# A change to a kernel

A Trainium2 kernel in raw Bass. Each change is traced through the code before it is run; then its result is given, and at the end why.

## The inputs

From the reference program:

~~~python
D_MODEL = 1024
BATCH = 1
SEQ = 256
DEPTH = 1
PLE_DIM = 256
HEAD_DIM = 64
A_Q_HEADS = 8
A_KV_HEADS = 2
A_GROUP = A_Q_HEADS // A_KV_HEADS
A_WINDOW = 128
B_HEADS = 8
B_PATTERNS = ((128, 1), (512, 4), (2048, 16))
N_HEADS_TOTAL = A_Q_HEADS + B_HEADS
A_Q = A_Q_HEADS * HEAD_DIM
A_KV = A_KV_HEADS * HEAD_DIM
B_W = B_HEADS * HEAD_DIM
D_IN = A_Q + 2 * A_KV + 3 * B_W
D_MIX = A_Q + B_W
D_FF = 2816
NUM_BUCKETS = 32
MAX_DISTANCE = 2048
BLOCK = 128
EPS = 1e-6
NEG_INF = -1e30
DEPTH_2 = 2
CTX_LEN = 256
GRID_W = 64
N_HEADS = 8
N_KV_HEADS = 2
KV_GROUP = N_HEADS // N_KV_HEADS
HEAD_DIM_2 = 128
ATTN_WIDTH = N_HEADS * HEAD_DIM_2
KV_WIDTH = N_KV_HEADS * HEAD_DIM_2
ROPE_AXIS_DIM = HEAD_DIM_2 // 2
ROPE_THETA = 10000.0
Q_BLOCK = 128
HYENA_WIDTH = D_MODEL // 2
HYENA_PROJ = 3 * HYENA_WIDTH
SHORT_CONV = 3
FILTER_EMB = 33
FILTER_BANDS = (FILTER_EMB - 1) // 2
FILTER_HIDDEN = 64
FILTER_OUT_GAIN = 0.05
DECAY_TARGET = 1e-2
FAST_DECAY_PCT = 0.3
SLOW_DECAY_PCT = 1.5
def setup_inputs(seed=0):
    out = dict(first_inputs(seed))
    for name, value in second_inputs(seed + 1).items():
        if name != "x":
            out[name + "_2"] = value
    return out
def setup_inputs(seed=0):
    import zlib
    import numpy as np
    out = dict(_drawn_inputs(seed))
    spreads = {}
    factors = {'sinks': 8.0,
     'ffn2_post_g': 3.675,
     'ple_pre_g': 4.846,
     'ctx_2': 3.844,
     'b_mod_2': 4.042,
     'q_norm_2': 8.0,
     'k_norm_2': 8.0,
     'conv_b_2': 8.0,
     'filt_freq_2': 3.848}
    for name, (base, spread) in spreads.items():
        noise = np.random.default_rng([zlib.crc32(name.encode()), seed]).standard_normal(out[name].shape)
        drawn = base * np.exp(spread * noise) if base else spread * noise
        out[name] = jnp.asarray(drawn.astype(out[name].dtype))
    for name, factor in factors.items():
        out[name] = (out[name] * factor).astype(out[name].dtype)
    return out
~~~

## The kernel

This version passes the check below. Parts that the changes do not touch are left out, as marked.

~~~python
from contextlib import ExitStack
import numpy as np
import concourse.bass as bass
from concourse import mybir
F32 = mybir.dt.float32
F32R = mybir.dt.float32r
ALU = mybir.AluOpType
ACT = mybir.ActivationFunctionType
AX = mybir.AxisListType
P = 128
D = 1024
KT = D // P
TX = 256
TB = 2 * TX
# ... lines 15 to 18 left out
RING = 3
AHEAD = 2
# ... lines 21 to 24 left out
HW = 512
HT = HW // P
FH = 64
FE = 33
CTILES = TB // P
MAGIC = 12582912.0
TWO_PI_HI = 6.28125
TWO_PI_LO = 2.0 * np.pi - 6.28125
PI_IN = 3.1415925
# ... lines 34 to 39 left out
def shape_tables():
# ... lines 41 to 56 left out
    row = np.repeat(np.arange(TX // 64, dtype=np.float32), 64)
# ... lines 58 to 67 left out
    lin = np.linspace(0.0, 1.0, TX, dtype=np.float32)[:, None]
# ... lines 69 to 87 left out
def param_rows():
# ... lines 89 to 96 left out
    at, used = {}, []
    for g, names in enumerate(tiles):
        row = 0
# ... lines 100 to 104 left out
PAR_AT, PAR_USED = param_rows()
# ... lines 106 to 110 left out
FIRST, TOTAL = {}, 0
for _name, _n in STAGES:
    FIRST[_name] = TOTAL
# ... lines 114 to 116 left out
MODC = 24
MODS = 2 * MODC
# ... lines 119 to 128 left out
def lin(i, step, const):
    return const if i is None else i * step + const
def steps(eng, stage, body, tail=0):
# ... lines 132 to 138 stand in the diff
    if turns:
        with eng.Fori(0, turns) as i:
            for u in range(3):
                body(i, head + u, c0 + head + u)
    for j in range(n - tail, n):
        body(None, j, c0 + j)
def two_blocks_kernel(nc, d):
    with ExitStack() as ctx:
        sems = {}
        def S(name):
            if name not in sems:
                sems[name] = ctx.enter_context(nc.semaphore(name))
            return sems[name]
        K = 1024
# ... lines 153 to 155 left out
        def at(name, shape, off, dt=F32):
            assert off + 4 * int(np.prod(shape[1:])) <= slab, name
            return nc.alloc_sbuf_tensor_at(name, shape, dt, offset=base + off)
# ... lines 159 to 170 left out
        DFT = at("DFT", [P, 2, 2, TB], 120 * K)
        IDFT = at("IDFT", [P, CTILES, TX], 128 * K)
        KR = at("KR", [P, 2, 2, TX], 132 * K)
        KIZ = at("KIZ", [P, 2, 2, TX], 136 * K)
        KRX = at("KRX", [P, 2, TX], 140 * K)
        ROT = at("ROT", [P, P], 142 * K)
        HHI, HLO = at("HHI", [P, HT, TB], 120 * K, F32R), at("HLO", [P, HT, TB], 132 * K, F32R)
        A = 144 * K
# ... lines 179 to 184 left out
        SQ1, SQ2 = at("SQ1", [P, KT, TX], A), at("SQ2", [P, KT, TB], A)
# ... lines 186 to 189 left out
        KS = at("KS", [P, TX], A + 23 * K)
        SB1 = [at(f"SB1{i}", [P, 4, TX], A + (24 + 6 * i) * K) for i in range(2)]
        SB0 = [at(f"SB0{i}", [P, 4, P], A + (28 + 6 * i) * K) for i in range(2)]
        PT1 = [at(f"PT1{i}", [P, 4, 3 * P], A + (36 + 6 * i) * K) for i in range(2)]
        QKV = at("QKV", [P, 12, TB], A)
        VT2 = at("VT2", [P, 8, P], A + 24 * K)
        HSQ = at("HSQ", [P, 2, TB], 192 * K)
        PB = at("PB", [P, 2, 2, TB], A + 32 * K)
        PT2 = at("PT2", [P, 2, 4, TX], A + 40 * K)
        BR = at("BR", [P, 2, TX], 196 * K)
# ... lines 200 to 207 stand in the diff
        YS = at("YS", [P, 2, CTILES, TX], A + 32 * K)
        VTT = at("VTT", [P, 2, HW], 124 * K)
        A2HI, A2LO = at("A2HI", [P, KT, TB], A + 16 * K, F32R), at("A2LO", [P, KT, TB], A + 32 * K, F32R)
        MG = at("MG", [P, KT, TB], A)
        YF, OUTS = at("YF", [P, KT, TX], A + 16 * K), at("OUTS", [P, 2, D], A + 24 * K)
# ... lines 213 to 218 left out
        PAR = at("PAR", [P, 4, P], 202 * K)
# ... lines 220 to 233 left out
        PS = ctx.enter_context(nc.psum_tensor("PS", [P, 8, 512], F32))
        bias_rows = nc.dram_tensor("bias_rows", (16, 384), F32).ap()
        def par(name, first=0, n=1):
            g, row, rows = PAR_AT[name]
            return PAR[:, g, row + first:row + first + n]
# ... lines 239 to 242 left out
        def ring1(j):
            return PS[:, 4 + j % 3, :].rearrange("p (t n) -> p t n", t=2)
# ... lines 245 to 251 stand in the diff
        def acc(m, n):
            return PS[:, m, :] if n == TB else PS[:, m // 2, m % 2 * TX:m % 2 * TX + TX]
        def acc_ready(eng, stage, inst, m, n):
# ... lines 255 to 261 stand in the diff
            return PS[:, STAT_BANK[n_norm], 0:P * t]
        def load_rows(eng, name):
            g, row, rows = PAR_AT[name]
            src = d[name]
            dims = " ".join("abc"[:len(src.shape)])
            flat = src.rearrange(f"{dims} -> ({dims})") if len(src.shape) > 1 else src
            width = FH if g == 3 else P
            eng.dma_start(GS[row:row + rows, g, 0:width], flat.rearrange("(r n) -> r n", n=width)).then_inc(S(f"in_par{g}"), 16)
        block = ctx.enter_context(nc.Block())
        @block.sync
        def _(sp):
            def load(i, c, src, dst, half=lambda ap, t: ap[:, t * (ap.shape[1] // 2):(t + 1) * (ap.shape[1] // 2), :]):
                if c >= RING:
                    sp.wait_ge(S("lo_done"), lin(i, 3, c - RING + 1))
                for t in range(2):
                    sp.dma_start(half(dst(RAW[:, c % RING, :]), t), half(src, t)).then_inc(S(f"raw{c % RING}"), 16)
            def cols(w, n_first, k=KT, width=2 * P):
                return w.rearrange("(k p) n -> p k n", p=P)[:, :, bass.ds(n_first, width)]
            def by_k(k):
                return lambda r: r.rearrange("p (k n) -> p k n", k=k)
            def mod_load(t):
                if mod_slot(t) >= 5 and mod_turns(t) == 1:
                    sp.wait_ge(S("pe_done"), FIRST["b1_out"])
# ... lines 285 to 292 left out
                src = d["w_mod_2"][layer][P * k:P * k + P, 2048 * r:2048 * r + 2048]
                sp.dma_start(MRAW[mod_slot(t)][:, :, :], src.rearrange("p (b n) -> p b n", b=4)).then_inc(S(f"mod_raw{mod_slot(t)}"), 16)
            def gate_up(stage, w, layer=None):
                view = w.rearrange("(k p) (t n) -> p k t n", p=P, t=2)
                def body(i, j, c):
                    if c == 1:
                        sp.wait_ge(S("in_par0"), 16 * sum(at[0] == 0 for at in PAR_AT.values()))
                    load(i, c, view[:, :, :, bass.ds(lin(i, 3 * P, j * P), P)],
                         lambda r: r.rearrange("p (k t n) -> p k t n", k=KT, t=2), lambda ap, t: ap[:, :, t, :])
                    if layer == 0 and i is None and j == 1:
                        sp.dma_start(PST[:, :, :], d["p"][0, 0].rearrange("(t p) n -> p t n", p=P)).then_inc(S("in_p"), 16)
                        sp.dma_start(CS[:, :, :], d["ctx_2"][0].rearrange("(t p) n -> p t n", p=P)).then_inc(S("in_ctx"), 16)
                    if layer == 0 and j >= 6:
                        if j < 9:
                            mod_load(j - 6)
                        elif j >= 11:
                            mod_load(j - 8)
                    if layer == 1 and j == 0:
                        for t in range(31, 36):
                            mod_load(t)
                    if layer == 1 and 7 <= j < 19:
                        mod_load(j + 29)
                if layer is None:
                    steps(sp, stage, body)
                else:
                    for j in range(FT):
                        body(None, j, FIRST[stage] + j)
            def down(stage, w):
                view = w.rearrange("(k p) n -> p k n", p=P)
                def body(i, j, c):
# ... lines 323 to 344 stand in the diff
            down("ffn1_dn", d["ffn1_w_down"][0])
            plain("b1_in", d["w_in"][0])
# ... lines 347 to 352 left out
            down("ffn2_dn", d["ffn2_w_down"][0])
            load(None, FIRST["ple_proj"], d["w_ple_proj"][0].rearrange("(k p) n -> p k n", p=P), by_k(2))
# ... lines 355 to 383 left out
        def _(pool):
# ... lines 385 to 405 left out
            for b in range(2):
                src = bass.AP(tensor=bias_rows.tensor, offset=8 * b * 384, ap=[[1, P], [384, 8], [1, TX]])
                pool.dma_start(BIAS[b][:, :, :], src).then_inc(S("bias_in"), 16)
            def x_update(u):
                for k in range(KT):
                    pool.wait_ge(S("xt"), KT * u + k + 1)
                    pool.tensor_tensor(X[:, k, 0:TX], X[:, k, 0:TX], TU[:, k, :], ALU.add).then_inc(S("xu"), 1)
# ... lines 413 to 427 left out
            x_update(2)
            add_squares(3, 6)
# ... lines 430 to 436 stand in the diff
                        .then_inc(S("h_cos"), 1)
                if layer == 0:
                    ctx_over_rms(1)
        @block.scalar
        def _(act):
            def split_w(i, c):
                if c >= TOTAL:
                    return
                act.wait_ge(S(f"raw{c % RING}"), lin(i, 32, 32 * (c // RING + 1)))
                if c >= RING:
                    act.wait_ge(S("pe_done"), lin(i, 3, c - RING + 1))
                act.activation(WHI[:, c % RING, :], RAW[:, c % RING, :], ACT.Copy).then_inc(S("hi_done"), 1)
            def split_h(i, inst, stage, j, hb, shi, n):
                act.wait_ge(S("h"), lin(i, 6, FT * inst + 2 * j + 2))
                if j >= RING:
                    act.wait_ge(S("pe_done"), lin(i, 3, FIRST[stage] + j - RING + 1))
                act.activation(shi[:, j % RING, :, 0:n], hb[:, bass.ds(lin(i, 6, 2 * j), 2), 0:n], ACT.Copy)\
                   .then_inc(S("hs_hi"), 1)
            def first_hidden(inst, hb, shi, n):
                for j in range(AHEAD):
                    split_h(None, inst, None, j, hb, shi, n)
# ... lines 458 to 463 stand in the diff
                    if i is not None or j + AHEAD < FT // 2:
# ... lines 465 to 470 stand in the diff
                act.activation(RT[:, 0:P * t], stat_row(n_norm, t), ACT.Sqrt, scale=1.0 / D, bias=EPSC[:, 0:1])\
                   .then_inc(S("n_std"), 1)
            def squares(src, dst, ready, ks=range(KT)):
                for k in ks:
                    ready(k)
                    act.activation(dst(k), src(k), ACT.Square).then_inc(S("n_sq"), 1)
            def gained(name, ready):
# ... lines 478 to 480 left out
                for k in range(0, KT, 4):
                    act.activation(SQ1[:, k:k + 4, :], X[:, k:k + 4, 0:TX], ACT.Square).then_inc(S("n_sq"), 4)
            def silus1(stage, inst, pre):
                def body(i, j, c):
                    if i is None and j == FT - 1:
                        first_hidden(inst, HB1, SHI1, TX)
                    split_w(i, c + AHEAD)
                    if i is None and j == 0:
                        norm_std(pre, 2)
                    act.wait_ge(S("gu"), lin(i, 3, FT * inst + j + 1))
                    act.activation(GU[:, j % RING, 0, :], GU[:, j % RING, 0, :], ACT.Silu).then_inc(S("sil"), 1)
                    if inst == 0 and i is None and j == 0:
                        act.wait_ge(S("p_ev"), 1)
                        act.activation(PHI[:, :, :], P32[:, :, :], ACT.Copy).then_inc(S("p_hi"), 1)
# ... lines 495 to 510 left out
            for inst, (pre, post) in enumerate(((0, 1), (4, 5))):
# ... lines 512 to 532 left out
                for g in range(4):
                    s = g % 2
                    act.wait_ge(S("a_nm"), g + 1)
                    for b in range(8):
                        src = SB1[s][:, b, :] if b < 4 else SB0[s][:, b - 4, :]
# ... lines 538 to 549 left out
                act.wait_ge(S("mod_used"), 31)
                for part in range(2):
                    for j in (range(3), range(3, 4))[part]:
                        split_w(None, FIRST["b1_out"] + j + AHEAD)
                    squares(lambda k: FB[:, k, :], lambda k: SQ1[:, k, :], lambda k: act.wait_ge(S("f_ev"), k // 2 + 1),
# ... lines 555 to 576 stand in the diff
            def modulated(n_norm, inst, which, shift, t, ready, squared=0):
                n = P * t
                squares(lambda k: X[:, k, 0:n], lambda k: SQ2[:, k, 0:n], ready, range(squared, KT))
                if t == 4:
                    act.wait_ge(S("n_ss"), n_norm + 1)
                    for g, sem in ((0, "n_stdx"), (TX, "n_std")):
                        act.activation(RT[:, g:g + TX], stat_row(n_norm, t)[:, g:g + TX], ACT.Sqrt, scale=1.0 / D,
                                       bias=EPSC[:, 0:1]).then_inc(S(sem), 1)
                else:
                    norm_std(n_norm, t)
# ... lines 587 to 600 left out
            def ctx_hi(inst, k):
                act.wait_ge(S("xmc"), KT * inst + k + 1)
                act.activation(AHI2[:, k, TX:TB], SQ2[:, k, TX:TB], ACT.Copy).then_inc(S("ctx_hi"), 1)
            for layer in range(2):
# ... lines 605 to 610 left out
                for q in range(6):
                    n = TB if layer == 0 or q >= 4 else TX
                    c = FIRST[f"qkv{layer}"] + q
# ... lines 614 to 628 stand in the diff
                    act.wait_ge(S("h_ss"), 5 * layer + pair + 1)
# ... lines 630 to 632 left out
                for q in range(6):
# ... lines 634 to 639 left out
                    split_w(None, c + AHEAD)
                    act.wait_ge(S("pe_done"), c + 1)
                    for t in range(2):
                        m = 2 * q + t
# ... lines 644 to 651 stand in the diff
                        act.wait_ge(S("h_ss"), 5 * layer + 1)
# ... lines 653 to 658 left out
                for grp in range(nt // TX):
# ... lines 660 to 663 left out
                    act.activation(VTT[:, :, :], PS[:, 0:2, :], ACT.Copy).then_inc(S("y_vt"), 1)
                units = [(0, h) for h in range(NH2)] + ([(1, h) for h in range(NH2)] if layer == 0 else [])
                u0 = 2 * NH2 * layer
                def exps(u):
# ... lines 668 to 670 left out
                    for t in range(2):
                        src = PS[:, 2 * s + t, :] if grp == 0 else PS[:, 2 * s, TX * t:TX * t + TX]
# ... lines 673 to 696 left out
                for j in range(2):
# ... lines 698 to 701 left out
                    src = PS[:, 4 * j:4 * j + 4, 0:nt]
# ... lines 703 to 747 left out
        def _(dve):
            def split_w(i, c):
                if c >= TOTAL:
                    return
                dve.wait_ge(S("hi_done"), lin(i, 3, c + 1))
                dve.tensor_tensor(WLO[:, c % RING, :], RAW[:, c % RING, :], WHI[:, c % RING, :].bitcast(F32), ALU.subtract)\
                   .then_inc(S("lo_done"), 1)
# ... lines 755 to 758 left out
            def first_hidden(inst, hb, shi, slo, n):
                for j in range(AHEAD):
                    split_h(None, inst, j, hb, shi, slo, n)
            def mod_columns():
                g, row, _ = PAR_AT["b_mod_2"]
                rows = PS[:, 5, :].rearrange("p (c b x) -> p b c x", c=4, b=4)
                dve.wait_ge(S("mod_tr"), 1)
                for layer in range(2):
                    bias = PAR[:, g, row + 48 * layer:row + 48 * layer + 48].rearrange("p (r b c) -> p r b c", r=3, b=4)
                    mods = MOD[:, layer, :, :].rearrange("p (r b c) v -> p r b c v", r=3, b=4)
                    for r in range(3):
# ... lines 770 to 780 stand in the diff
            def norm_row(n_norm, t):
                dve.wait_ge(S("n_std"), n_norm + 1)
# ... lines 783 to 790 left out
            def branch(src, gain, inst=None, name=None):
                for k in range(KT):
                    dve.scalar_tensor_tensor(out=TU[:, k, :], in0=src(k), scalar=gain(k), in1=RT[:, 0:TX],
                                             op0=ALU.mult, op1=ALU.mult).then_inc(S("xt"), 1)
# ... lines 795 to 830 left out
            for inst, (pre, post) in enumerate(((0, 1), (4, 5))):
# ... lines 832 to 853 left out
                if inst == 1:
                    dve.wait_ge(S("mod_ev"), 12)
                    for layer, w in ((0, 0), (0, 1), (1, 0), (1, 1)):
                        first, name = ((8, "norm_mix_2"), (32, "norm_ffn_2"))[w]
# ... lines 858 to 865 left out
                def z_tiles(i, j, c):
# ... lines 867 to 873 left out
                    g, row, _ = PAR_AT["b_in"]
# ... lines 875 to 941 left out
                for j in range(4):
                    c = FIRST["b1_out"] + j
                    split_w(None, c + AHEAD)
                    dve.wait_ge(S("pe_done"), c + 1)
                    dve.tensor_tensor(FB[:, 2 * j:2 * j + 2, :], ring1(j), over_tokens(par("b_out", 2 * j, 2), TX), ALU.add)\
                       .then_inc(S("f_ev"), 1)
                norm_row(3, 2)
                dve.wait_ge(S("f_ev"), 4)
                branch(lambda k: FB[:, k, :], lambda k: par("attn_post_g", k), 3, "ffn2_pre_g")
            split_w(None, FIRST["ple_proj"] + AHEAD)
            def embedded(j):
                dve.wait_ge(S("pg_sig"), j + 1)
                dve.tensor_tensor(FB[:, 2 * j:2 * j + 2, :], PG[:, 2 * j:2 * j + 2, :], projected(j), ALU.mult).then_inc(S("f_ev"), 1)
# ... lines 955 to 964 stand in the diff
                dve.tensor_tensor(GU[:, j % RING, :, :], ringp(j), over_tiles(RT[:, 0:TX], 2), ALU.mult).then_inc(S("pg"), 1)
# ... lines 966 to 969 left out
            dve.wait_ge(S("f_ev"), 8)
            branch(lambda k: FB[:, k, :], lambda k: par("ple_post_g", k))
            split_w(None, FIRST["ple_gate"] + 3 + AHEAD)
            def modulated(n_norm, inst, a_inst, which, shift, t):
# ... lines 974 to 985 left out
                for k in range(KT):
                    dve.scalar_tensor_tensor(out=SQ2[:, k, 0:TX], in0=X[:, k, 0:TX], scalar=GM[:, layer, which, k, 0:1],
                                             in1=RT[:, 0:TX], op0=ALU.mult, op1=ALU.mult).then_inc(S("xm"), 1)
                    if k == 6 and halves == 2:
                        dve.wait_ge(S("n_std"), n_norm + 1)
# ... lines 991 to 1001 left out
                       .then_inc(S("ctx_lo"), 1)
# ... lines 1003 to 1037 stand in the diff
                    dve.wait_ge(S("h_std"), 2 * layer + 1)
                    for kv in range(2):
# ... lines 1040 to 1054 left out
                for q in range(6):
# ... lines 1056 to 1061 left out
                    for t in range(2):
# ... lines 1063 to 1066 left out
                        dve.scalar_tensor_tensor(out=y3[:, :, 1:TX], in0=u3[:, :, 0:TX - 1], scalar=par("conv_w_2", 36 * layer + m),
                                                 in1=y3[:, :, 1:TX], op0=ALU.mult, op1=ALU.add).then_inc(S("hy_taps"), 1)
                        dve.wait_ge(S("hy_taps"), 24 * layer + 2 * m + 1)
                        dve.scalar_tensor_tensor(out=y3[:, :, 0:TX - 1], in0=u3[:, :, 1:TX],
                                                 scalar=par("conv_w_2", 36 * layer + 24 + m), in1=y3[:, :, 0:TX - 1],
                                                 op0=ALU.mult, op1=ALU.add).then_inc(S("hy_taps"), 1)
                        if m >= 8:
# ... lines 1074 to 1081 stand in the diff
                rotated(4, 6)
                tq = nt // P
# ... lines 1084 to 1088 left out
                def maxima(u):
# ... lines 1090 to 1092 left out
                    src = PS[:, 2 * s:2 * s + 2, :] if grp == 0 else PS[:, 2 * s, :].rearrange("p (t n) -> p t n", t=2)
                    dve.tensor_reduce(NM[:, s, 2:4], src, AX.X, ALU.max, negate=True).then_inc(S("b_nm"), 1)
# ... lines 1095 to 1241 left out
        def _(pe):
# ... lines 1243 to 1251 left out
            def by_columns(i, c, outs, hi, lo, n, k_tiles=KT, width=2 * P, ready=None, between=None):
                chunk_ready(i, c)
                if ready:
# ... lines 1255 to 1260 left out
                    last.then_inc(S("pe_done"), 1)
# ... lines 1262 to 1267 left out
                last.then_inc(S("pe_done"), 1)
            def by_halves(c, outs, hi, lo, x_lo, ctx_lo):
                chunk_ready(None, c)
                for half, (sem, before) in enumerate((x_lo, ctx_lo)):
                    g = slice(TX * half, TX * half + TX)
                    for k in range(KT):
                        pe.wait_ge(S(sem), before + k + 1)
                        for t, out in enumerate(outs):
# ... lines 1276 to 1281 stand in the diff
                def body(i, j, c):
                    chunk_ready(i, c)
                    pe.wait_ge(S("hs_lo"), lin(i, 3, FT // 2 * inst + j + 1))
                    end = i is None and j == FT // 2 - 1
                    for m in range(KT):
                        for kk in range(2):
                            start = i is None and j == 0 and kk == 0 and (n == TB or m % 2 == 0)
                            last = product(acc(m, n), *weights(c, m, kk, D), shi[:, j % RING, kk, 0:n],
# ... lines 1290 to 1302 stand in the diff
                for q in range(4):
                    last = pe.transpose(PS[:, 5, q * P:q * P + P], MROW[:, q * P:q * P + P], IDENT[:, :])
                last.then_inc(S("mod_tr"), 1)
            def modulation(*ts):
                for t in ts:
# ... lines 1308 to 1313 left out
                    last.then_inc(S("mod_used"), 1)
            def n_stat(n_norm):
                return 4 if n_norm in (8, 9, 10) else 2
            def norm_sums(n_norm, t, src, ks=range(KT)):
                for k in ks:
                    pe.wait_ge(S("n_sq"), KT * n_norm + k + 1)
                    last = pe.matmul(stat_row(n_norm, t), ONES[:, :], src[:, k, 0:P * t], start=k == 0, stop=k == KT - 1)
                    if k == KT - 1:
                        last.then_inc(S("n_ss"), 1)
            def norm_sum_added(count, n_norm):
                pe.wait_ge(S("n_pre"), 3 * count + 3)
                pe.matmul(stat_row(n_norm, 2), ONES[:, :], SQ1[:, 0, :], start=True, stop=True).then_inc(S("n_ss"), 1)
# ... lines 1326 to 1364 left out
            for inst, (pre, post) in enumerate(((0, 1), (4, 5))):
                f = f"ffn{inst + 1}"
                def gate_up(i, j, c):
                    first = i is None and j == 0
# ... lines 1369 to 1475 left out
                for j in range(4):
                    if j >= RING:
                        pe.wait_ge(S("f_ev"), j - RING + 1)
                    out = ring1(j)
                    by_columns(None, FIRST["b1_out"] + j, [out[:, 0, :], out[:, 1, :]], AHI1, ALO1, TX,
                               ready=wait_k("act_lo", 2 * KT) if j == 0 else None,
                               between=(lambda last: norm_sums(3, 2, SQ1, range(4))) if j == 3 else None)
                modulation(31)
                norm_sums(3, 2, SQ1, range(4, KT))
                modulation(32, 33, 34, 35)
            pe.wait_ge(S("p_lo"), 1)
            pe.wait_ge(S("gu"), 2 * FT)
            pe.wait_ge(S("mod_ev"), 12)
            c = FIRST["ple_proj"]
            chunk_ready(None, c)
            for m in range(KT):
                if m == 6:
                    pe.wait_ge(S("n_std"), 6)
# ... lines 1494 to 1535 stand in the diff
                                last = pe.matmul(PS[:, 6 + ct % 2, :], DFT[:, r, t, ct * P:ct * P + P], HF[:, t, r, :],
# ... lines 1537 to 1544 stand in the diff
                        pe.wait_ge(S("qkv_ev"), 6 * layer + q - RING + 1)
                    out = ring2(q, n)
# ... lines 1547 to 1549 left out
                    else:
                        if q == 4 and layer == 1:
# ... lines 1552 to 1558 stand in the diff
                    pe.wait_ge(S("f_fix"), 2 * layer + 2)
                    for kv in range(2):
# ... lines 1561 to 1578 left out
                for q in range(6):
                    if q < RING:
                        pe.wait_ge(S("qkv_ev"), 6 * layer + q + RING + 1)
                    else:
# ... lines 1583 to 1589 stand in the diff
                    elif q >= 3:
# ... lines 1591 to 1761 left out
~~~

## The check

Each version is built for the chip and then run in the instruction-level simulator with its race detector on. The run must end, and the outputs must be finite and agree with the reference within bounds. A version can fail by a data race, a semaphore race, a deadlock, NaN or inf, wrong values, a read of memory that it has not written, or a refusal by the build. The simulator fills memory that was never written with NaN and refuses most reads of bytes that still belong to an earlier tile.

## Change 1, to the kernel above

~~~diff
--- before.py
+++ after.py
@@ -132,7 +132,7 @@
     n, c0 = CHUNKS[stage], FIRST[stage]
     head = 3 + (n - 3 - tail) % 3
     turns = (n - head - tail) // 3
-    if turns < 2:
+    if turns < 2 or stage == "ffn2_dn":
         head, turns, tail = n, 0, 0
     for j in range(head):
         body(None, j, c0 + j)
@@ -200,8 +200,8 @@
         ROPE = at("ROPE", [P, 2, TX], 198 * K)
         FW4, DEC = at("FW4", [FH, 2 * HW], A + 36 * K), at("DEC", [P, 2, HW], A + 32 * K)
         HF = at("HF", [P, 2, 2, HW], A + 40 * K)
-        ZF = at("ZF", [FE, TX], 192 * K)
-        FW = [at(f"FW{i}", [FE if i == 0 else FH, FH], 193 * K + 256 * i) for i in range(3)]
+        ZF = [at("ZF0", [FE, TX], A + 31 * K), at("ZF1", [FE, TX], 192 * K)]
+        FW = [[at(f"FW{l}{i}", [FE if i == 0 else FH, FH], off + 256 * i) for i in range(3)] for l, off in enumerate((129 * K, 193 * K))]
         FU = at("FU", [FH, 4, TX], A + 24 * K)
         HA = at("HA", [FH, 3, TX], A + 28 * K)
         HY = at("HY", [P, 12, TB], A + 24 * K)
@@ -245,7 +245,7 @@
         def projected(b):
             return PS[:, (5, 6, 7, 4)[b], :].rearrange("p (t n) -> p t n", t=2)
         def ringp(j):
-            return PS[:, j % 3, :].rearrange("p (t n) -> p t n", t=2)
+            return PS[:, j % 2, :].rearrange("p (t n) -> p t n", t=2)
         def ring2(j, n):
             s = 2 * (j % 3)
             return PS[:, s:s + 2, :] if n == TB else PS[:, s, :].rearrange("p (t n) -> p t n", t=2)
@@ -255,7 +255,7 @@
             banks = KT if n == TB else KT // 2
             b = m if n == TB else m // 2
             if b < banks - 1:
-                eng.wait_ge(S(f"acc{inst}"), b + 1)
+                eng.wait_ge(S("acc"), (0, 3, 6, 13)[inst] + b + 1)
             else:
                 eng.wait_ge(S("pe_done"), FIRST[stage] + FT // 2)
         def stat_row(n_norm, t):
@@ -323,22 +323,38 @@
                     load(i, c, view[:, bass.ds(lin(i, 6, 2 * j), 2), :], by_k(2))
                     if stage == "ffn1_dn" and i is None and j < 3:
                         mod_load(14 + j)
+                    if stage == "ffn2_dn" and j == 0:
+                        filter_tables(0)
                 steps(sp, stage, body, tail=2)
             def plain(stage, w, first=0):
-                steps(sp, stage, lambda i, j, c: load(i, c, cols(w, lin(i, 6 * P, first + 2 * P * j)), by_k(KT)))
+                def body(i, j, c):
+                    load(i, c, cols(w, lin(i, 6 * P, first + 2 * P * j)), by_k(KT))
+                    if stage == "ple_gate" and j == 2:
+                        dft_table(0)
+                steps(sp, stage, body)
+            def filter_tables(layer):
+                if layer == 0:
+                    sp.wait_ge(S("mod_used"), MODS)
+                for dst, src in ((FW[layer][0][:, :], d["filt_w1_2"][layer]), (ZF[layer][:, :], d["zfeat"]),
+                                 (FW[layer][1][:, :], d["filt_w2_2"][layer]), (FW[layer][2][:, :], d["filt_w3_2"][layer]),
+                                 (FW4[:, :], d["filt_w4_2"][layer]), (DEC[:, :, :], d["decay"].rearrange("(t p) n -> p t n", p=P))):
+                    sp.dma_start(dst, src).then_inc(S("filter"), 16)
+            def dft_table(layer):
+                if layer == 0:
+                    sp.wait_ge(S("pe_done"), FIRST["ple_proj"])
+                sp.dma_start(DFT[:, :, :, :], d["dft"].rearrange("r (t p) n -> p r t n", p=P)).then_inc(S("dft"), 16)
             def tables(layer):
                 if layer == 0:
                     sp.wait_ge(S("xu"), 4 * KT)
                 else:
                     sp.wait_ge(S("xd"), 2 * KT)
                 sp.wait_ge(S("pe_done"), FIRST[f"qkv{layer}"])
-                for dst, src in ((FW[0][:, :], d["filt_w1_2"][layer]), (ZF[:, :], d["zfeat"]),
-                                 (FW[1][:, :], d["filt_w2_2"][layer]), (FW[2][:, :], d["filt_w3_2"][layer]),
-                                 (FW4[:, :], d["filt_w4_2"][layer]), (DEC[:, :, :], d["decay"].rearrange("(t p) n -> p t n", p=P)),
-                                 (DFT[:, :, :, :], d["dft"].rearrange("r (t p) n -> p r t n", p=P)),
-                                 (IDFT[:, :, :], d["idft"].rearrange("(t p) n -> p t n", p=P)),
+                if layer == 1:
+                    filter_tables(1)
+                    dft_table(1)
+                for dst, src in ((IDFT[:, :, :], d["idft"].rearrange("(t p) n -> p t n", p=P)),
                                  (ROPE[:, :, :], d["rope"]), (ROT[:, :], d["rot"])):
-                    sp.dma_start(dst, src).then_inc(S(f"tables{layer}"), 16)
+                    sp.dma_start(dst, src).then_inc(S("tables"), 16)
             sp.dma_start(IDENT[:, :], d["ident"]).then_inc(S("in_ident"), 16)
             sp.dma_start(XS[:, :, :], d["x"][0].rearrange("(t p) n -> p t n", p=P)).then_inc(S("in_x"), 16)
             gate_up("ffn1_gu", d["ffn1_w_gu"][0], 0)
@@ -430,7 +446,7 @@
             x_update(3)
             for layer in range(2):
                 ctx_over_rms(2 * layer)
-                pool.wait_ge(S(f"tables{layer}"), 160)
+                pool.wait_ge(S("tables"), 48 * (layer + 1))
                 for r, j in enumerate((8, 0, 2, 4, 6)):
                     pool.wait_ge(S("h_rot"), 5 * layer + r + 1)
                     pool.tensor_tensor(QKV[:, j:j + 2, 0:TX], QKV[:, j:j + 2, 0:TX], over_tiles(ROPE[:, 0, :], 2), ALU.mult)\
@@ -458,6 +474,9 @@
             def mod_rows():
                 act.wait_ge(S("mod_used"), MODS)
                 act.activation(MROW[:, :], PS[:, 7, :], ACT.Copy).then_inc(S("mod_row"), 1)
+            def filter_sine(layer, l):
+                act.wait_ge(S("f_arg"), 6 * (3 * layer + l + 1))
+                act.activation(HA[:, l, :], FU[:, 1, :], ACT.Sin).then_inc(S("f_h"), 1)
             def down(stage, inst, hb, shi, n):
                 def body(i, j, c):
                     split_w(i, c + AHEAD)
@@ -465,6 +484,8 @@
                         split_h(i, inst, stage, j + AHEAD, hb, shi, n)
                     if inst == 1 and i is None and j == 0:
                         mod_rows()
+                    if inst == 1 and j in (4, 6, 8):
+                        filter_sine(0, j // 2 - 2)
                 steps(act, stage, body, tail=2)
             def norm_std(n_norm, t):
                 act.wait_ge(S("n_ss"), n_norm + 1)
@@ -555,22 +576,34 @@
                             range(4 * part, 4 * part + 4))
                 norm_std(3, 2)
                 gained("ffn2_pre_g", lambda k: act.wait_ge(S("xu"), KT + k + 1))
+            split_w(None, FIRST["ple_proj"] + AHEAD)
             gained("ple_pre_g", lambda k: act.wait_ge(S("xu"), 2 * KT + k + 1))
-            split_w(None, FIRST["ple_proj"] + AHEAD)
+            def spectrum_out(ct):
+                act.wait_ge(S("s_ct"), ct + 1)
+                src = PS[:, 7 if ct == 3 else 2, :].rearrange("p (h n) -> p h n", h=2)
+                act.activation((KR if ct < 2 else KIZ)[:, :, ct % 2, :], src, ACT.Copy).then_inc(S("s_ev"), 1)
+                if ct == 0:
+                    act.activation(KRX[:, :, :], src, ACT.Copy).then_inc(S("s_ev"), 1)
             def embedded_squares(j):
                 act.wait_ge(S("f_ev"), 4 + j + 1)
                 act.activation(SQ1[:, 2 * j:2 * j + 2, :], FB[:, 2 * j:2 * j + 2, :], ACT.Square).then_inc(S("n_sq"), 2)
             for j in range(4):
-                if j < 3:
+                if j == 0:
+                    split_w(None, FIRST["ple_gate"] + AHEAD)
+                    split_w(None, FIRST["ple_gate"] + 1 + AHEAD)
+                    spectrum_out(0)
+                    norm_std(6, 2)
+                if j == 2:
                     split_w(None, FIRST["ple_gate"] + j + AHEAD)
-                if j == 0:
-                    norm_std(6, 2)
                 act.wait_ge(S("pg"), j + 1)
                 act.activation(PG[:, 2 * j:2 * j + 2, :], GU[:, j % RING, :, :], ACT.Sigmoid).then_inc(S("pg_sig"), 1)
-                if j:
+                if j == 0:
+                    spectrum_out(1)
+                else:
                     embedded_squares(j - 1)
             embedded_squares(3)
             norm_std(7, 2)
+            spectrum_out(2)
             split_w(None, FIRST["ple_gate"] + 3 + AHEAD)
             def mod_tile(first, k, v):
                 return MOD[:, layer, first + k, v:v + 1]
@@ -614,15 +647,17 @@
                     split_w(None, c + AHEAD)
                     act.wait_ge(S("pe_done"), c + 1)
                     act.activation(QKV[:, 2 * q:2 * q + 2, 0:n], ring2(q, n), ACT.Copy).then_inc(S("qkv_ev"), 1)
-                    if q < 3:
-                        act.wait_ge(S("f_arg"), 6 * (3 * layer + q + 1))
-                        act.activation(HA[:, q, :], FU[:, 1, :], ACT.Sin).then_inc(S("f_h"), 1)
+                    if layer == 0 and q == 0:
+                        spectrum_out(3)
+                    if layer == 1 and q < 3:
+                        filter_sine(1, q)
                     if q in (1, 2) and layer == 1:
                         ctx_modulated(2, 0, 0, range(4 * q - 4, 4 * q))
-                act.wait_ge(S("f_k"), 2 * layer + 1)
-                for h in range(2):
-                    act.activation(KR[:, h, :, :], PS[:, 6:8, TX * h:TX * h + TX], ACT.Copy).then_inc(S("f_kc"), 1)
-                act.activation(KRX[:, :, :], PS[:, 6, :].rearrange("p (h n) -> p h n", h=2), ACT.Copy).then_inc(S("f_kc"), 1)
+                if layer == 1:
+                    act.wait_ge(S("f_k"), 1)
+                    for h in range(2):
+                        act.activation(KR[:, h, :, :], PS[:, 6:8, TX * h:TX * h + TX], ACT.Copy).then_inc(S("f_kc"), 1)
+                    act.activation(KRX[:, :, :], PS[:, 6, :].rearrange("p (h n) -> p h n", h=2), ACT.Copy).then_inc(S("f_kc"), 1)
                 def query_pair(pair):
                     if pair == 0:
                         act.wait_ge(S("h_kn"), 2 * layer + 2)
@@ -644,8 +679,8 @@
                         act.activation(HY[:, m, 0:nt], ring2(q, nt)[:, t, :], ACT.Identity,
                                        scale=par("conv_w_2", 36 * layer + 12 + m), bias=par("conv_b_2", 12 * layer + m))\
                            .then_inc(S("hy_mid"), 1)
-                    if q == 0:
-                        act.wait_ge(S("f_k"), 2 * layer + 2)
+                    if q == 0 and layer == 1:
+                        act.wait_ge(S("f_k"), 2)
                         for h in range(2):
                             act.activation(KIZ[:, h, :, :], PS[:, 6:8, TX * h:TX * h + TX], ACT.Copy).then_inc(S("f_kc"), 1)
                     if q == 1:
@@ -770,11 +805,39 @@
                         for v in range(2):
                             dve.tensor_tensor(mods[:, r, :, :, v], rows[:, :, :, 6 * layer + 2 * r + v], bias[:, r, :, :], ALU.add)\
                                .then_inc(S("mod_ev"), 1)
+            def network(layer, l):
+                a0 = 6 * (3 * layer + l)
+                dve.wait_ge(S("f_mm"), 3 * layer + l + 1)
+                row = PAR_AT[f"filt_b{l + 1}_2"][1] + layer
+                fr = PAR_AT["filt_freq_2"][1] + 3 * layer + l
+                dve.tensor_scalar(FU[:, 0, :], PS[0:FH, 7, 0:TX], PAR[0:FH, 3, row:row + 1], PAR[0:FH, 3, fr:fr + 1],
+                                  ALU.add, ALU.mult).then_inc(S("f_arg"), 1)
+                dve.wait_ge(S("f_arg"), a0 + 1)
+                dve.tensor_scalar(FU[:, 1, :], FU[:, 0, :], 1.0 / (2.0 * np.pi), MAGIC, ALU.mult, ALU.add)\
+                   .then_inc(S("f_arg"), 1)
+                dve.wait_ge(S("f_arg"), a0 + 2)
+                dve.tensor_scalar(FU[:, 2, :], FU[:, 1, :], -MAGIC, None, ALU.add).then_inc(S("f_arg"), 1)
+                dve.wait_ge(S("f_arg"), a0 + 3)
+                dve.scalar_tensor_tensor(out=FU[:, 3, :], in0=FU[:, 2, :], scalar=-TWO_PI_HI, in1=FU[:, 0, :],
+                                         op0=ALU.mult, op1=ALU.add).then_inc(S("f_arg"), 1)
+                dve.wait_ge(S("f_arg"), a0 + 4)
+                dve.scalar_tensor_tensor(out=FU[:, 0, :], in0=FU[:, 2, :], scalar=-TWO_PI_LO, in1=FU[:, 3, :],
+                                         op0=ALU.mult, op1=ALU.add).then_inc(S("f_arg"), 1)
+                dve.wait_ge(S("f_arg"), a0 + 5)
+                dve.tensor_scalar(FU[:, 1, :], FU[:, 0, :], PI_IN, -PI_IN, ALU.min, ALU.max).then_inc(S("f_arg"), 1)
+            def decay(layer, t):
+                dve.wait_ge(S("f_taps"), 2 * layer + t + 1)
+                for r in range(2):
+                    dve.tensor_tensor(HF[:, t, r, :], PS[:, 6 + r, :], DEC[:, t, :], ALU.mult).then_inc(S("f_dec"), 1)
             def down(stage, inst, hb, shi, slo, n):
                 def body(i, j, c):
                     split_w(i, c + AHEAD)
                     if i is not None or j + AHEAD < FT // 2:
                         split_h(i, inst, j + AHEAD, hb, shi, slo, n)
+                    if inst == 1 and j in (3, 5, 7):
+                        network(0, j // 2 - 1)
+                    if inst == 1 and j >= 9:
+                        decay(0, j - 9)
                     if inst == 1 and i is None and j == 2:
                         mod_columns()
                 steps(dve, stage, body, tail=2)
@@ -955,10 +1018,12 @@
             dve.wait_ge(S("pe_done"), FIRST["ple_proj"] + 1)
             for j in range(4):
                 c = FIRST["ple_gate"] + j
-                if j < 3:
+                if j == 0:
                     split_w(None, c + AHEAD)
-                if j == 0:
+                    split_w(None, c + 1 + AHEAD)
                     norm_row(6, 2)
+                if j == 2:
+                    split_w(None, c + AHEAD)
                 dve.wait_ge(S("pe_done"), c + 1)
                 if j >= RING:
                     dve.wait_ge(S("pg_sig"), j - RING + 1)
@@ -1003,35 +1068,12 @@
             for layer in range(2):
                 nt = TB if layer == 0 else TX
                 modulated(8 + 2 * layer, 2 * layer, 5 + 2 * layer, 0, 0, 4)
-                def network(l):
-                    a0 = 6 * (3 * layer + l)
-                    dve.wait_ge(S("f_mm"), 3 * layer + l + 1)
-                    row = PAR_AT[f"filt_b{l + 1}_2"][1] + layer
-                    fr = PAR_AT["filt_freq_2"][1] + 3 * layer + l
-                    dve.tensor_scalar(FU[:, 0, :], PS[0:FH, 7, 0:TX], PAR[0:FH, 3, row:row + 1], PAR[0:FH, 3, fr:fr + 1],
-                                      ALU.add, ALU.mult).then_inc(S("f_arg"), 1)
-                    dve.wait_ge(S("f_arg"), a0 + 1)
-                    dve.tensor_scalar(FU[:, 1, :], FU[:, 0, :], 1.0 / (2.0 * np.pi), MAGIC, ALU.mult, ALU.add)\
-                       .then_inc(S("f_arg"), 1)
-                    dve.wait_ge(S("f_arg"), a0 + 2)
-                    dve.tensor_scalar(FU[:, 2, :], FU[:, 1, :], -MAGIC, None, ALU.add).then_inc(S("f_arg"), 1)
-                    dve.wait_ge(S("f_arg"), a0 + 3)
-                    dve.scalar_tensor_tensor(out=FU[:, 3, :], in0=FU[:, 2, :], scalar=-TWO_PI_HI, in1=FU[:, 0, :],
-                                             op0=ALU.mult, op1=ALU.add).then_inc(S("f_arg"), 1)
-                    dve.wait_ge(S("f_arg"), a0 + 4)
-                    dve.scalar_tensor_tensor(out=FU[:, 0, :], in0=FU[:, 2, :], scalar=-TWO_PI_LO, in1=FU[:, 3, :],
-                                             op0=ALU.mult, op1=ALU.add).then_inc(S("f_arg"), 1)
-                    dve.wait_ge(S("f_arg"), a0 + 5)
-                    dve.tensor_scalar(FU[:, 1, :], FU[:, 0, :], PI_IN, -PI_IN, ALU.min, ALU.max).then_inc(S("f_arg"), 1)
-                def decay(t):
-                    dve.wait_ge(S("f_taps"), 2 * layer + t + 1)
-                    for r in range(2):
-                        dve.tensor_tensor(HF[:, t, r, :], PS[:, 6 + r, :], DEC[:, t, :], ALU.mult).then_inc(S("f_dec"), 1)
-                beside = [lambda: network(0), lambda: network(1), lambda: network(2), lambda: decay(0), lambda: decay(1),
-                          lambda: None]
                 for q in range(6):
                     split_w(None, FIRST[f"qkv{layer}"] + q + AHEAD)
-                    beside[q]()
+                    if layer == 1 and q < 3:
+                        network(1, q)
+                    elif layer == 1 and q < 5:
+                        decay(1, q - 3)
                     if q in (1, 2) and layer == 1:
                         ctx_low(2, range(4 * q - 4, 4 * q))
                 def keys():
@@ -1074,8 +1116,13 @@
                             dve.wait_ge(S("hy_taps"), 24 * layer + 2 * m + 2)
                             dve.tensor_tensor(HY[:, m, 0:nt], HY[:, m, 0:nt], HY[:, m - 4, 0:nt], ALU.mult).then_inc(S("hy_v"), 1)
                     if q == 0:
-                        dve.wait_ge(S("f_kc"), 5 * layer + 5)
-                        dve.tensor_copy(KRX[0:1, :, :], PS[0:1, 6, :].rearrange("p (h n) -> p h n", h=2)).then_inc(S("f_fix"), 1)
+                        if layer == 0:
+                            dve.wait_ge(S("s_ev"), 5)
+                            dve.tensor_copy(KRX[0:1, :, :], KIZ[0:1, :, 0, :]).then_inc(S("f_fix"), 1)
+                            dve.wait_ge(S("f_fix"), 1)
+                        else:
+                            dve.wait_ge(S("f_kc"), 5)
+                            dve.tensor_copy(KRX[0:1, :, :], PS[0:1, 6, :].rearrange("p (h n) -> p h n", h=2)).then_inc(S("f_fix"), 1)
                         dve.memset(KIZ[0:1, :, 0, :], 0.0).then_inc(S("f_fix"), 1)
                 rotated(2, 2)
                 rotated(3, 4)
@@ -1276,6 +1323,24 @@
                             last = product(out[:, g], *weights(c, t, k, 2 * P), hi[:, k, g], lo[:, k, g],
                                            half == 0 and k == 0, k == KT - 1, shared=True)
                 last.then_inc(S("pe_done"), 1)
+            def network(layer, l):
+                if l == 0:
+                    pe.wait_ge(S("filter"), 96 * (layer + 1))
+                else:
+                    pe.wait_ge(S("f_h"), 3 * layer + l)
+                pe.matmul(PS[0:FH, 7, 0:TX], FW[layer][l][:, :], ZF[layer][:, :] if l == 0 else HA[:, l - 1, :], start=True, stop=True)\
+                  .then_inc(S("f_mm"), 1)
+            def taps(layer, t):
+                if t == 0:
+                    pe.wait_ge(S("f_h"), 3 * layer + 3)
+                    if layer == 1:
+                        pe.wait_ge(S("n_std"), 11)
+                else:
+                    pe.wait_ge(S("f_dec"), 4 * layer + 2)
+                for r in range(2):
+                    last = pe.matmul(PS[:, 6 + r, :], HA[:, 2, t * P:t * P + P], FW4[:, r * HW:r * HW + HW],
+                                     start=True, stop=True)
+                last.then_inc(S("f_taps"), 1)
             def down(stage, inst, shi, slo, n, n_norm, squared):
                 lag = 2 if n == TB else 1
                 per_bank = 1 if n == TB else 2
@@ -1290,13 +1355,17 @@
                                            slo[:, j % RING, kk, 0:n], start, end and kk == 1, shared=True)
                         if end and (m + 1) % per_bank == 0:
                             b = m // per_bank
-                            last.then_inc(S(f"acc{inst}" if m < KT - 1 else "pe_done"), 1)
+                            last.then_inc(S("acc" if m < KT - 1 else "pe_done"), 1)
                             if b >= lag:
                                 norm_sums(n_norm, n_stat(n_norm), squared, range(per_bank * (b - lag), per_bank * (b - lag + 1)))
                     if not end:
                         last.then_inc(S("pe_done"), 1)
                     if inst == 1 and i is None and j == 1:
                         mod_turn()
+                    if inst == 1 and j in (2, 4, 6):
+                        network(0, j // 2 - 1)
+                    if inst == 1 and j in (8, 9):
+                        taps(0, j - 8)
                 steps(pe, stage, body, tail=2)
             def mod_turn():
                 pe.wait_ge(S("mod_row"), 1)
@@ -1494,42 +1563,48 @@
                 for k in range(2):
                     last = product(projected(m // 2)[:, m % 2, :], *weights(c, m, k, D), PHI[:, k, :], PLO[:, k, :], k == 0, k == 1)
             last.then_inc(S("pe_done"), 1)
+            def spectrum_tile(ct, parts):
+                if ct == 0 and 0 in parts:
+                    pe.wait_ge(S("dft"), 16)
+                    pe.wait_ge(S("f_dec"), 4)
+                    pe.wait_ge(S("xt"), 2 * KT + 6)
+                elif ct < 3 and 0 in parts:
+                    pe.wait_ge(S("s_ev"), ct + 1)
+                elif 0 in parts:
+                    pe.wait_ge(S("f_ev"), 7)
+                for a in parts:
+                    r, t = a // 2, a % 2
+                    last = pe.matmul(PS[:, 7 if ct == 3 else 2, :], DFT[:, r, t, ct * P:ct * P + P], HF[:, t, r, :],
+                                     start=a == 0, stop=a == 3)
+                if 3 in parts:
+                    last.then_inc(S("s_ct"), 1)
             for j in range(4):
-                if j < RING:
+                if j < 2:
                     pe.wait_ge(S("xt"), 2 * KT + 2 * j + 2)
                 else:
-                    pe.wait_ge(S("pg"), j - RING + 1)
+                    pe.wait_ge(S("pg"), j - 1)
                 out = ringp(j)
                 by_columns(None, FIRST["ple_gate"] + j, [out[:, 0, :], out[:, 1, :]], AHI1, ALO1, TX,
                            ready=wait_k("act_lo", 4 * KT) if j == 0 else None,
                            between=(lambda last: norm_sums(7, 2, SQ1, range(2))) if j == 3 else None)
+                if j == 0:
+                    spectrum_tile(0, range(4))
                 if j == 1:
                     norm_sum_added(3, 6)
-            norm_sums(7, 2, SQ1, range(2, KT))
+                    spectrum_tile(1, range(4))
+            norm_sums(7, 2, SQ1, range(2, 6))
+            spectrum_tile(2, range(2))
+            norm_sums(7, 2, SQ1, range(6, KT))
+            spectrum_tile(2, range(2, 4))
+            spectrum_tile(3, range(1))
             for layer in range(2):
                 nt = TB if layer == 0 else TX
-                def network(l):
-                    if l == 0:
-                        pe.wait_ge(S(f"tables{layer}"), 160)
-                    else:
-                        pe.wait_ge(S("f_h"), 3 * layer + l)
-                    pe.matmul(PS[0:FH, 7, 0:TX], FW[l][:, :], ZF[:, :] if l == 0 else HA[:, l - 1, :], start=True, stop=True)\
-                      .then_inc(S("f_mm"), 1)
-                def taps(t):
-                    if t == 0:
-                        pe.wait_ge(S("f_h"), 3 * layer + 3)
-                        pe.wait_ge(S("n_std"), 9 + 2 * layer)
-                    else:
-                        pe.wait_ge(S("f_dec"), 4 * layer + 2)
-                    for r in range(2):
-                        last = pe.matmul(PS[:, 6 + r, :], HA[:, 2, t * P:t * P + P], FW4[:, r * HW:r * HW + HW],
-                                         start=True, stop=True)
-                    last.then_inc(S("f_taps"), 1)
                 def spectrum(half):
                     if half == 0:
-                        pe.wait_ge(S("f_dec"), 4 * layer + 4)
+                        pe.wait_ge(S("dft"), 32)
+                        pe.wait_ge(S("f_dec"), 8)
                     else:
-                        pe.wait_ge(S("f_kc"), 5 * layer + 3)
+                        pe.wait_ge(S("f_kc"), 3)
                     for ct in (2 * half, 2 * half + 1):
                         for r in range(2):
                             for t in range(2):
@@ -1537,8 +1612,10 @@
                                                  start=r + t == 0, stop=r + t == 2)
                     last.then_inc(S("f_k"), 1)
                 norm_sums(8 + 2 * layer, 4, SQ2, range((0, 6)[layer], KT))
-                beside = [lambda: network(0), lambda: network(1), lambda: network(2), lambda: taps(0), lambda: taps(1),
-                          lambda: spectrum(0)]
+                if layer == 0:
+                    spectrum_tile(3, range(1, 4))
+                beside = [lambda: network(1, 0), lambda: network(1, 1), lambda: network(1, 2), lambda: taps(1, 0),
+                          lambda: taps(1, 1), lambda: spectrum(0)]
                 for q in range(6):
                     n = TB if layer == 0 or q >= 4 else TX
                     if q >= RING:
@@ -1552,7 +1629,8 @@
                             pe.wait_ge(S("ctx_lo"), 3 * KT)
                         by_columns(None, FIRST[f"qkv{layer}"] + q, outs, AHI2, ALO2, n,
                                    ready=wait_k("act_lo", KT * (5 + 2 * layer)) if q == 0 else None)
-                    beside[q]()
+                    if layer == 1:
+                        beside[q]()
                 tq = nt // P
                 def key_sums():
                     pe.wait_ge(S("h_sq"), 5 * layer + 1)
@@ -1583,7 +1661,7 @@
                         pe.wait_ge(S("hy_taps"), 24 * layer + 4 * (q - RING + 1))
                     out = ring2(q, nt)
                     by_columns(None, FIRST[f"hy{layer}"] + q, [out[:, 0, :], out[:, 1, :]], AHI2, ALO2, nt)
-                    if q == 0:
+                    if q == 0 and layer == 1:
                         spectrum(1)
                     elif q == 1:
                         key_sums()
~~~

### Trace

1. The hunks in order.
   - `steps` unrolls `ffn2_dn`.
   - `ZF`/`FW` become per layer: ZF0 at A+31K, FW0x at 129K.
   - `ringp` uses banks 0 and 1.
   - The per-instance `acc` semaphores become one, with bases 0, 3, 6, 13.
   - SP splits its tables into `filter`, `dft` and `tables`.
   - Pool waits `tables` at 48 per layer.
   - ACT gains `filter_sine` in the down stage, `spectrum_out` in `ple_gate`, and a moved `split_w`.
   - DVE lifts out `network` and `decay` and runs them in `ffn2_dn`; its `ple_gate` splits move, and KRX/KIZ are fixed from SBUF in layer 0.
   - PE runs `network`/`taps` (banks 7, 6) in `ffn2_dn` and `spectrum_tile` (banks 2, 7) in `ple_gate`; layer 1 keeps the old form.

2. `steps`: `acc_ready` gives the stage FT//2 chunks. With 11 chunks and tail 2, head was 3+6%3 = 3 and turns 2. Now all 11 bodies get `i=None`. `end` is true only at j=10 and `start` only at j=0, and `j + AHEAD < FT // 2` stops the hidden split at j=8. This holds.

3. `acc`: at n=TX an increment falls at m=1,3,5 (m=7 goes to `pe_done`), so 3 per instance, giving bases 0, 3, 6. Instance 2 at n=TB gives 7, so base 13. All come from PE, whose matmuls complete in program order as the Trainium skill's TensorE page states. Counts agree.

4. New buffers in bytes from A: FU 24–28K, HA 28–31K, ZF0 31–32K, DEC 32–36K, FW4 36–40K, HF 40–48K. These do not overlap each other. FW0x is 129K to 129.75K, inside IDFT (128–132K). IDFT is loaded in `tables(0)` after `pe_done` reaches `FIRST["qkv0"]`, which is after the PE networks of layer 0. Other owners of these regions during `ffn2_dn` are in lines left out; `filter_tables(0)` waits `mod_used` 48.

5. DMA counts: six filter copies give 96, and PE waits `96 * (layer + 1)`. `dft` gives 16 then 32. `tables` has three copies, 48 per layer. All are full counts, so no partial completion is consumed.

6. Does the pipeline in `ffn2_dn` deadlock? PE `network(0,0)` follows chunk 2; DVE `network` is at j=3, sine at ACT j=4, PE `network(0,1)` after chunk 4. ACT at j=4 splits chunk 6, which needs `pe_done` only through chunk 3. DVE at j=3 needs `hi_done` for chunk 5, given at ACT j=3. The pattern repeats to `f_h` 3 at ACT j=8, and PE `taps(0,0)` follows chunk 8. DVE at j=9 first splits dn+11, whose ACT half needs `pe_done` through chunk 8. PE `taps(0,1)` after chunk 9 then gets `f_dec` 2. No cycle.

7. Banks at entry: `mod_rows` reads bank 7, and PE `mod_turn` waits `mod_row` before `network` writes bank 7. Bank 6 at `taps(0,0)`: gate/up readers come earlier on the chain DVE → `f_arg` → ACT → `f_h` 3 that PE waits for. Closed.

8. Banks at exit. The last readers are in `decay(0, 1)` at DVE j=10: `dve.tensor_tensor(HF[:, t, r, :], PS[:, 6 + r, :], DEC[:, t, :], ALU.mult)`, r=0,1, counting `f_dec` 3 and 4. The next writer is the PE `ple_proj` loop. `projected(m // 2)` takes banks (5,6,7,4), so m=2,3 write bank 6 and m=4,5 write bank 7. What makes PE wait for `f_dec` 4 before m=2?

9. The waits before m=2 are `p_lo` 1, `gu` 2*FT, `mod_ev` 12 and `chunk_ready(None, c)`. The first two are met before the down stage ends. `mod_ev` 12 comes from `mod_columns` at DVE j=2. `chunk_ready` concerns the weight chunk: `ple_proj` is dn+11, split by DVE as `c + AHEAD` at j=9, ahead even of `decay(0,0)`. So a `lo_done` wait says nothing about j=10.

10. Could PE's chunk 10 carry the order? Its weights and hidden slice are split at DVE j=8. The `norm_sums` at its end wait `n_sq`, which ACT's `squares` raise once PE's `acc` and `pe_done` are met; that path does not pass through DVE's `decay(0,1)`. `taps(0,1)` waits only `f_dec` 2, i.e. `decay(0,0)`.

11. The wait `n_std` 6 stands at m==6, after banks 6 and 7 are written, and also comes from ACT. The first wait that covers the read is `pe.wait_ge(S("f_dec"), 4)` in `spectrum_tile(0)`, after `ple_gate` chunk 0. Unchanged left-out PE lines cannot be read, but a wait there on a later DVE product such as `xt` would make the m==6 wait needless.

12. So DVE reads of banks 6 and 7 and PE writes to the same banks are unordered. On a usual schedule chunk 10 takes long enough that the reads finish first, so values may well be right. The PSUM page warns that a PE write against a VectorE read of one bank × quadrant is a collision and must be guarded by a semaphore. An ordering-based detector reports it.

13. `ple_gate`: `spectrum_tile(0)` writes bank 2 after `xt` 2*KT+6, which covers the `branch` reads of m=4,5 there. Bank 2 is reused after `s_ev` 2, then 3. Bank 7 waits `f_ev` 7, the `embedded(2)` read. `s_ev` totals 2+1+1+1 = 5, matching the DVE wait. `ringp` at two banks waits `pg` 1 for j=2 and 2 for j=3. Consistent.

14. ACT at j=0 splits gate chunks 2 and 3; chunk 3 needs `pe_done` through gate chunk 0 and a load behind `dft_table(0)`, which waits only for the end of `ffn2_dn`. `spectrum_out(0)` precedes `norm_std(6)`, and PE needs neither for gate chunk 1. No cycle.

15. KRX/KIZ: row 0 of the ct=2 tile lies in `KIZ[0:1, :, 0, :]`; it is copied to KRX, then `f_fix` 1 is awaited before the memset. `f_fix` still adds 2 per layer.

16. Weighing: only steps 8–12 leave a fault, a missing order between `decay(0,1)` and the `ple_proj` matmuls into banks 6 and 7. Counts, deadlock paths and values otherwise close. The residual doubt lies in left-out lines. The forecast is a data race on PSUM.

Verdict before the run: it fails with a data race (chance of passing: 30 in 100).

### Result

The version failed with a data race.

~~~text
PsumBankConflict: PSUM bank conflict (core 0): PE WRITE(PS) and the earlier DVE READ(PS) both use PSUM bank 6, partitions 0-31, and nothing orders them: the earlier instruction is DVE instruction #351 and engine PE is only synchronized with DVE instructions through #349.
Prior Instruction I-3695 : DVE TensorTensor wait:S[f_taps]>=2 out=[dt.float32@HF_114_set+1024:[[2048, 128], [1, 512]]] in=[dt.float32@PS_set+3072:[[4096, 128], [1, 512]], dt.float32@DEC_113_set+512:[[1024, 128], [1, 512]]] op=AluOpType.mult  update:S[f_dec]++1
Current Instruction I-9508 :  PE Matmult out=[dt.float32@PS_set+3072:[[4096, 128], [1, 256]]] in=[dt.float32r@PHI_67_set:[[512, 128], [1, 256]], dt.float32r@WHI_51_set+2304:[[6144, 128], [1, 128]]] start_tensor_calc=True stop_tensor_calc=False tile_size=(128, 128) tile_position=(0, 0) 
~~~

## Trying a fix

Step 8 names this fault: the read of `PS_set+3072` (bank 6) at `f_taps` 2, DVE #351, is `decay(0, 1)` with r=0; the matmul I-9508 is `ple_proj` m=2. PE is synchronized only through #349. PE must wait for `f_dec` 4, covering banks 6 and 7.

~~~diff
--- before.py
+++ after.py
@@ -1556,4 +1556,5 @@
             pe.wait_ge(S("gu"), 2 * FT)
             pe.wait_ge(S("mod_ev"), 12)
+            pe.wait_ge(S("f_dec"), 4)
             c = FIRST["ple_proj"]
             chunk_ready(None, c)
~~~

`f_dec` reaches 4 only after both reads of `decay(0, 1)`, so the matmuls into banks 6 and 7 come after them. No cycle arises: at j=10 DVE needs `f_taps` 2 and the split of chunk dn+12, which asks `pe_done` only through chunk 9. No count changes. The remaining risk is a second unordered access that this one hid, in the spectrum tiles or in buffers whose other owners stand in left-out lines. Chance of passing: 77 in 100.

The patched version passed the check.

The pass confirms that one wait closes the only fault the check reported; it times nothing, and the patched version was not run on a chip. The patch cures the fault and keeps the whole change. It gives up a little overlap: m=0 and m=1 write bank 5 and need no such wait, so it could stand before m=2. The printed code shows no other place to mend.

## Why change 1 failed

The rule is in the message and on the PSUM page of the Trainium skill: two engines on one bank and quadrant need a semaphore between them.

Before the change `decay` and `taps` of layer 0 ran beside the `qkv0` chunks, after `ple_proj`. The next PE writer of their banks was `spectrum(0)`, which waited `f_dec` `4 * layer + 4`, so both reads of the last `decay` were covered.

On a chip nothing orders the pair either. An overlap would raise `PSUM_COLLISION` with wrong data, and an early PE write would feed wrong taps to `HF`. Whether timing makes them meet is not run.

The trace in hindsight. The forecast made before the first run was right, and steps 8, 9, 10 and 12 decided it.

In step 7 the claim on bank 6 rests on gate/up readers in left-out code. Step 4 likewise leaves other owners of the moved buffers to unprinted lines.

Step 11 argued from the m==6 wait about unseen lines, a guess; the message settles it. Its sentence that the first wait covering the read is `f_dec` 4 in `spectrum_tile(0)` is false. Before `ple_gate` chunk 0 PE already waits `xt` `2 * KT + 2`, which DVE raises in the third `branch`, likely right after the `ffn2_dn` stage and so after `decay(0, 1)` in its own order. That wait too comes after m=2, so the fault stands.

The patched version's pass settles the doubts on counts, buffers and deadlock for the simulator. The numbers 3, 6, 13 for `acc`, 96 and 48 for the loads and 5 for `s_ev` recount correctly.

To carry over. When work that uses PSUM banks is moved, find the next access to each bank by another engine in the new place and check that waits order it after the last one before it. The wait may be on that access's own count, here `f_dec` 4 and not 2, or on anything ordered after it.
